# A change to a kernel

A Trainium2 kernel in Tile for eight cores. Each change is traced through the code before it is run; then its result is given, and at the end why.

## The inputs

From the reference program:

~~~python
D_MODEL = 2048
BATCH = 1
SEQ = 256
DEPTH = 2
CHUNK = 64
LN_EPS = 1e-5
ALPHA = (2 * DEPTH) ** 0.25
BETA = (8 * DEPTH) ** -0.25
N_EVEN = (DEPTH + 1) // 2
N_ODD = DEPTH // 2
CONV_CH = D_MODEL // 2
CONV_WIDTH = 31
HGRN_HEADS = 8
HGRN_DK = 128
HGRN_DV = (D_MODEL // 2) // HGRN_HEADS
HGRN_KDIM = HGRN_HEADS * HGRN_DK
HGRN_VDIM = HGRN_HEADS * HGRN_DV
FOX_HEADS = 8
FOX_DH = 128
FOX_WIDTH = FOX_HEADS * FOX_DH
FOX_QBLOCK = 128
CA_HEADS = 8
CA_DH = 128
CA_WIDTH = CA_HEADS * CA_DH
CA_LEFT_CHUNKS = 8
CA_BAND = (CA_LEFT_CHUNKS + 1) * CHUNK
REL_CLIP = 256
REL_TABLE = (CHUNK - 1) + REL_CLIP + 1
D_FF = 4 * D_MODEL
EVEN_IN = 2 * CONV_CH + 2 * HGRN_KDIM + 2 * HGRN_VDIM
ODD_IN = 3 * FOX_WIDTH + FOX_HEADS + 3 * CA_WIDTH
kernel_name = 'hybrid_conv_hgrn2_fox_chunkattn_trunk'
_drawn_inputs = setup_float32
def setup_float32(seed: int = 0) -> dict:
    key = jax.random.key(0)
    ks = jax.random.split(key, 19)
    f32 = jnp.float32
    def nrm(k, shape, scale):
        return scale * jax.random.normal(k, shape, f32)
    return {
        'x': nrm(ks[0], (BATCH, SEQ, D_MODEL), 1.0),
        'ev_w_in': nrm(ks[1], (N_EVEN, D_MODEL, EVEN_IN), D_MODEL ** -0.5),
        'ev_conv_w': nrm(ks[2], (N_EVEN, CONV_WIDTH, CONV_CH), CONV_WIDTH ** -0.5),
        'ev_conv_b': nrm(ks[3], (N_EVEN, CONV_CH), 0.02),
        'ev_conv_ln_g': 1.0 + nrm(ks[4], (N_EVEN, CONV_CH), 0.1),
        'ev_conv_ln_b': nrm(ks[5], (N_EVEN, CONV_CH), 0.02),
        'hgrn_lb_logits': nrm(ks[6], (N_EVEN + 1, HGRN_KDIM), 0.1),
        'ev_gnorm_g': 1.0 + nrm(ks[7], (N_EVEN, HGRN_VDIM), 0.1),
        'ev_w_out': nrm(ks[8], (N_EVEN, CONV_CH + HGRN_VDIM, D_MODEL), (CONV_CH + HGRN_VDIM) ** -0.5 * BETA),
        'od_w_in': nrm(ks[9], (N_ODD, D_MODEL, ODD_IN), D_MODEL ** -0.5),
        'fox_b_f': 3.0 + nrm(ks[10], (N_ODD, FOX_HEADS), 0.5),
        'rel_bias': nrm(ks[11], (N_ODD, CA_HEADS, REL_TABLE), 0.5),
        'od_w_out': nrm(ks[12], (N_ODD, FOX_WIDTH + CA_WIDTH, D_MODEL), (FOX_WIDTH + CA_WIDTH) ** -0.5 * BETA),
        'ln_mix_g': 1.0 + nrm(ks[13], (DEPTH, D_MODEL), 0.1),
        'ln_mix_b': nrm(ks[14], (DEPTH, D_MODEL), 0.02),
        'mlp_w1': nrm(ks[15], (DEPTH, D_MODEL, D_FF), D_MODEL ** -0.5),
        'mlp_w2': nrm(ks[16], (DEPTH, D_FF, D_MODEL), D_FF ** -0.5 * BETA),
        'ln_mlp_g': 1.0 + nrm(ks[17], (DEPTH, D_MODEL), 0.1),
        'ln_mlp_b': nrm(ks[18], (DEPTH, D_MODEL), 0.02),
    }
def setup_float32(seed=0):
    import zlib
    import numpy as np
    out = dict(_drawn_inputs(seed))
    spreads = {}
    factors = {'ev_conv_b': 8.0,
     'ev_conv_ln_g': 3.05,
     'ev_conv_ln_b': 8.0,
     'hgrn_lb_logits': 8.0,
     'ev_gnorm_g': 3.743,
     'fox_b_f': 36.92,
     'rel_bias': 3.23}
    for name, (base, spread) in spreads.items():
        noise = np.random.default_rng([zlib.crc32(name.encode()), seed]).standard_normal(out[name].shape)
        drawn = base * np.exp(spread * noise) if base else spread * noise
        out[name] = jnp.asarray(drawn.astype(out[name].dtype))
    for name, factor in factors.items():
        out[name] = (out[name] * factor).astype(out[name].dtype)
    return out
def setup_inputs():
    return {k: jnp.asarray(v).astype(jnp.bfloat16) for k, v in setup_float32(0).items()}
~~~

## The kernel

This version passes the check below.

~~~python
import numpy as np
import ml_dtypes
import concourse.bass as bass
from concourse import mybir
ALL = ("core_a", "core_b", "hbm")
G = [list(range(8))]
BF = mybir.dt.bfloat16
F32 = mybir.dt.float32
ACT = mybir.ActivationFunctionType
ALU = mybir.AluOpType
AX = mybir.AxisListType
ALPHA = 4.0 ** 0.25
EPS = 1e-5
NEG = -1e30
SCALE = 128 ** -0.5
LEVELS = (64, 32, 16, 8, 4, 2, 1)
def input_shard_spec():
    return {"mlp_w1": (None, None, ALL), "mlp_w2": (None, ALL, None)}
def _consts():
    i = np.arange(128)
    r, c = i[:, None], i[None, :]
    parts = {}
    parts["ident"] = (r == c)
    parts["inv"] = np.full((128, 128), 1.0 / 128)
    parts["inv2k"] = np.full((128, 128), 1.0 / 2048)
    late = {}
    late["ones"] = np.ones((128, 128))
    late["after"] = (r > c)
    late["sel8"] = (c % 8 == r)
    late["nsel"] = np.where((c[:, :1] * 0 + np.arange(256)[None, :]) // 128 == r, -1.0, 0.0)
    late["isca"] = (c >= 64) & (r >= 0)
    late["isfox"] = (c < 64) & (r >= 0)
    late["anti"] = (r + c == 127)
    late["tri"] = (r <= c)
    late["blk8"] = (r // 8 == c // 8) / 2048.0
    late["causal"] = np.where(c <= r, 0.0, NEG)
    late["chunk"] = np.where((r < 64) & (c >= 64), NEG, 0.0)
    m, msk = [], []
    for w in LEVELS:
        blk = c // (2 * w)
        mid = blk * 2 * w + w
        second = c >= mid
        m.append(np.where(second, (r >= mid) & (r <= c), (r > c) & (r < mid)))
        msk.append((r // (2 * w) == c // (2 * w)) & (r % (2 * w) < w) & (c % (2 * w) >= w))
    m.append(r <= c)
    msk.append(r == c)
    parts["M"] = np.concatenate(m, 1)
    parts["mask"] = np.concatenate(msk, 1)
    parts.update(late)
    off, cols, at = 0, [], {}
    for k, v in parts.items():
        at[k] = (off, v.shape[1])
        off += v.shape[1]
        cols.append(np.asarray(v, np.float32))
    return np.concatenate(cols, 1).astype(ml_dtypes.bfloat16), at
def kernel(tc, ins, outs):
    nc = tc.nc
    pid = nc.partition_id()
    ctab, at = _consts()
    ncol = ctab.shape[1]
    cdram = nc.inline_tensor(ctab, name="ctab")
    from contextlib import ExitStack
    with ExitStack() as es:
        es.enter_context(tc.manual_schedule(engines={mybir.EngineType.PE}))
        wp = es.enter_context(tc.sbuf_pool(name="wp", bufs=1))
        sp = es.enter_context(tc.sbuf_pool(name="sp", bufs=1))
        rp = es.enter_context(tc.sbuf_pool(name="rp", bufs=2))
        pp = es.enter_context(tc.psum_pool(name="pp", bufs=8))
        s0es = ExitStack()
        lp = [s0es.enter_context(tc.sbuf_pool(name="s0", bufs=1))]
        cnt = [0]
        def S(shape, dt, name):
            return sp.tile(shape, dt, name=name, tag=name)
        def T(shape, dt, name, bufs=1):
            cnt[0] += 1
            return lp[0].tile(shape, dt, name=f"{name}_{cnt[0]}", tag=name, bufs=bufs)
        def R(shape, dt, tag, bufs=2):
            cnt[0] += 1
            return rp.tile(shape, dt, name=f"{tag}_{cnt[0]}", tag=tag, bufs=bufs)
        def P(shape, dt=F32):
            cnt[0] += 1
            return pp.tile(shape, dt, name=f"ps_{cnt[0]}", tag="ps")
        def W(shape, tag, name):
            return wp.tile(shape, BF, name=name, tag=tag)
        mm = nc.tensor.matmul
        act = nc.scalar.activation
        v = nc.vector
        ld2 = nc.scalar.dma_start
        sync_dep = mybir.DependencyInfo(mybir.DependencyClass.Sync, mybir.DependencyReason.DATA)
        hist = []
        depth = [4]
        def ld(out, in_):
            i = nc.sync.dma_start(out=out, in_=in_)
            if len(hist) >= depth[0]:
                tc.add_manual_dep(i.ins, hist[-depth[0]].ins.name, sync_dep, reason="pace")
            hist.append(i)
            return i
        nc.scalar.preload_act_table_set("natural_log_exp_and_others")
        cst = S([128, ncol], BF, "cst")
        def C(k):
            o, n = at[k]
            return cst[:, o:o + n]
        wz = S([128, 128], BF, "wz")
        v.memset(wz[:], 0.0)
        rows = T([40, 128], BF, "rows")
        v.memset(rows[:], 0.0)
        xt = []
        for h in range(2):
            t = R([128, 2048], BF, "snd")
            xt.append(t)
            ld(out=t[:], in_=ins["x"][0, h * 128:(h + 1) * 128, :])
        e0, e1 = at["inv"][0], at["ones"][0]
        ld2(out=cst[:, 0:128], in_=cdram[:, 0:128])
        cw = ins["ev_conv_w"][0].rearrange("k (r c) -> k r c", r=8)
        ld2(out=rows[0:31, :], in_=cw[:, bass.ds(pid, 1), :].rearrange("k r c -> k (r c)"))
        for i, k in enumerate(("ev_conv_b", "ev_conv_ln_g", "ev_conv_ln_b", "ev_gnorm_g")):
            src = ins[k].rearrange("o (r c) -> o r c", r=8)
            ld2(out=rows[31 + i:32 + i, :], in_=src[:, bass.ds(pid, 1), :].rearrange("o r c -> o (r c)"))
        lbt = T([128, 2, 128], BF, "lbt")
        lbs = ins["hgrn_lb_logits"].rearrange("o (r c) -> o r c", r=8)
        for i in range(2):
            ld2(out=lbt[:, i, :], in_=lbs[i:i + 1, bass.ds(pid, 1), :].rearrange("o r c -> o (r c)").to_broadcast([128, 128]))
        lnrows = T([128, 128], BF, "lnrows")
        for i, k in enumerate(("ln_mix_g", "ln_mix_b", "ln_mlp_g", "ln_mlp_b")):
            ld2(out=lnrows[i * 32:(i + 1) * 32, :], in_=ins[k].rearrange("l (b p) -> (l b) p", p=128))
        lnf8 = S([8, 2, 256], BF, "lnf8")
        for i, k in enumerate(("ln_mlp_g", "ln_mlp_b")):
            ld2(out=lnf8[:, i, :], in_=ins[k][1:2, :].rearrange("o (b c) -> (o b) c", b=8))
        big = W([128, 16384], "A", "big0")
        def sub(o, n):
            return big[:, o * 2048:(o + n) * 2048].rearrange("p (j c) -> p j c", j=16)
        win0 = [sub(0, 1), sub(1, 1)]
        winfi = sub(2, 2)
        winq = sub(4, 1)
        wing = sub(5, 1)
        wsrc = ins["ev_w_in"][0].rearrange("(j p) (g r c) -> p j g r c", p=128, g=6, r=8)
        def wcol(g):
            return wsrc[:, :, g, bass.ds(pid, 1), :].rearrange("p j r c -> p j (r c)")
        for dst, g in ((win0[0], 0), (win0[1], 1), (winfi[:, :, 0:128], 3), (winfi[:, :, 128:256], 4), (winq, 2), (wing, 5)):
            for i in range(4):
                ld(out=dst[:, i * 4:i * 4 + 4, :], in_=wcol(g)[:, i * 4:i * 4 + 4, :])
            if g == 4:
                ld(out=cst[:, e0:e1], in_=cdram[:, e0:e1])
        def load_rows(src, t):
            s = src[0].rearrange("(s r p) c -> p s r c", s=2, r=8)
            for i in range(2):
                ld(out=t[:, i, :], in_=s[:, i, bass.ds(pid, 1), :].rearrange("p r c -> p (r c)"))
            return t
        def load_w1(l, tag):
            t = W([128, 16, 1024], tag, f"w1_{l}")
            s = ins["mlp_w1"][l].rearrange("(j p) c -> p j c", p=128)
            for c in range(0, 1024, 256):
                for j in range(0, 16, 4):
                    ld(out=t[:, j:j + 4, c:c + 256], in_=s[:, j:j + 4, c:c + 256])
            return t
        def load_w2(l, tag):
            t = W([128, 8, 2048], tag, f"w2_{l}")
            s = ins["mlp_w2"][l].rearrange("(j p) c -> p j c", p=128)
            for c in range(0, 2048, 512):
                for j in range(0, 8, 2):
                    ld(out=t[:, j:j + 2, c:c + 512], in_=s[:, j:j + 2, c:c + 512])
            return t
        ld(out=cst[:, e1:], in_=cdram[:, e1:])
        wout0 = load_rows(ins["ev_w_out"], big[:, 12288:16384].rearrange("p (i c) -> p i c", i=2))
        depth[0] = 3
        w1_0 = load_w1(0, "B")
        w2_0 = load_w2(0, "Cw")
        def warm(n):
            pw = P([128, 128])
            for _ in range(n):
                mm(pw[:], wz[:], wz[:], start=True, stop=True)
        ident = C("ident")
        warm(24)
        pt = P([128, 64], BF)
        nc.tensor.transpose(pt[:, 0:40], rows[:], cst[0:40, 0:40])
        cvec = S([128, 40], F32, "cvec")
        v.tensor_copy(cvec[:], pt[:, 0:40])
        conv_b, cln_g, cln_b, gno = (cvec[:, 31 + i:32 + i] for i in range(4))
        epst = S([128, 1], F32, "epst")
        v.memset(epst[:], EPS)
        ones8 = T([8, 128], F32, "ones8")
        v.memset(ones8[:], 1.0 / 1024)
        xT0 = [T([128, 16, 128], BF, f"xT0_{h}") for h in range(2)]
        for h in range(2):
            for q in range(4):
                pt = P([128, 512], BF)
                for b in range(4):
                    nc.tensor.transpose(pt[:, b * 128:(b + 1) * 128], xt[h][:, (q * 4 + b) * 128:(q * 4 + b + 1) * 128], ident)
                dst = xT0[h][:, q * 4:q * 4 + 4, :].rearrange("p b t -> p (b t)")
                if q % 2:
                    act(dst, pt[:], ACT.Copy)
                else:
                    v.tensor_copy(dst, pt[:])
        diag = T([128, 31, 128], BF, "diag")
        for k in range(31):
            eng = nc.gpsimd if k % 3 == 2 else v
            eng.tensor_scalar(diag[:, k, :], ident, cvec[:, k:k + 1], None, ALU.mult)
        lbd = T([128, 128], F32, "lbd")
        v.tensor_tensor(lbd[:], lbt[:, 1, :], lbt[:, 0, :], ALU.subtract)
        v.tensor_scalar(lbd[:], lbd[:], 40.0, None, ALU.min)
        act(lbd[:], lbd[:], ACT.Exp)
        lb = T([128, 128], F32, "lb")
        act(lb[:], lbd[:], ACT.Ln, bias=1.0)
        act(lb[:], lb[:], ACT.Exp, scale=-1.0)
        oml = T([128, 128], F32, "oml")
        v.tensor_tensor(oml[:], lbd[:], lb[:], ALU.mult)
        v.tensor_scalar(lb[:], lb[:], 1e-19, None, ALU.max)
        def proj_T(w, xT, dst):
            for j in range(16):
                mm(dst, w[:, j, :], xT[:, j, :], start=(j == 0), stop=(j == 15))
        def gated(dst, num, src, tag):
            e = T([128, 128], F32, tag, 3)
            v.tensor_scalar(e[:], src, -40.0, None, ALU.max)
            act(e[:], e[:], ACT.Exp, scale=-1.0)
            act(e[:], e[:], ACT.Ln, bias=1.0)
            act(e[:], e[:], ACT.Exp, scale=-1.0)
            v.tensor_tensor(dst, num, e[:], ALU.mult)
        hp = [T([128, 30 + 128], BF, f"hp{h}") for h in range(2)]
        v.memset(hp[0][:, 0:30], 0.0)
        mixT = [T([128, 2, 128], BF, f"mixT{h}") for h in range(2)]
        X = [dict(), dict()]
        def conv_in(h):
            pa = P([128, 128])
            proj_T(win0[0], xT0[h], pa[:])
            pg = P([128, 128])
            proj_T(win0[1], xT0[h], pg[:])
            gated(hp[h][:, 30:158], pa[:], pg[:], "sg")
            if h:
                v.tensor_copy(hp[1][:, 0:30], hp[0][:, 128:158])
        def conv_mm(h):
            pc = P([128, 128])
            for k in range(31):
                mm(pc[:], diag[:, k, :], hp[h][:, k:k + 128], start=(k == 0), stop=(k == 30))
            c2 = T([128, 2, 128], BF, f"cc{h}")
            cf = T([128, 128], F32, f"cf{h}")
            act(cf[:], pc[:], ACT.Identity, bias=conv_b)
            v.tensor_copy(c2[:, 0, :], cf[:])
            act(c2[:, 1, :], cf[:], ACT.Square)
            X[h].update(cf=cf, c2=c2)
        def conv_stat(h):
            pst = P([1, 256])
            mm(pst[:], wone[:, 0:1], X[h]["c2"][:].rearrange("p a t -> p (a t)"), start=True, stop=True)
            srow = T([1, 256], F32, f"srow{h}")
            v.tensor_copy(srow[:], pst[:])
            srec = T([8, 256], F32, f"srec{h}")
            with tc.collective(replica_groups=G, shared_outs=[srec[:]], sems=1, stream=('st', h)) as cc:
                (r,) = cc.sems
                inc = cc.remote_dma_broadcast_einops(srec[:], srow[:], remote_sem=r, repeat="R p f -> S (R p) f")
                cc.wait_inc(r, inc, acquire=[srec[:]])
            X[h]["srec"] = srec
        def conv_finish(h):
            pst = P([128, 256])
            mm(pst[:], ones8[:], X[h]["srec"][:], start=True, stop=True)
            m2 = T([128, 128], F32, "cm2", 2)
            act(m2[:], pst[:, 0:128], ACT.Square)
            z = T([128, 128], F32, "cz", 2)
            v.tensor_tensor(z[:], X[h]["cf"][:], pst[:, 0:128], ALU.subtract)
            v.tensor_tensor(m2[:], pst[:, 128:256], m2[:], ALU.subtract)
            act(m2[:], m2[:], ACT.Ln, bias=epst[:])
            act(m2[:], m2[:], ACT.Exp, scale=-0.5)
            v.scalar_tensor_tensor(z[:], z[:], cln_g, m2[:], ALU.mult, ALU.mult)
            v.tensor_scalar(z[:], z[:], cln_b, None, ALU.add)
            gated(mixT[h][:, 0, :], z[:], z[:], "cs")
        def fi_in(h):
            pf = P([128, 256])
            for j in range(16):
                mm(pf[:], xT0[h][:, j, :], winfi[:, j, :], start=(j == 0), stop=(j == 15))
            s = T([128, 128], F32, "fs", 2)
            gated(s[:], oml[:], pf[:, 0:128], "fe")
            f = T([128, 128], F32, "ff", 2)
            v.tensor_tensor(f[:], s[:], lb[:], ALU.add)
            act(f[:], f[:], ACT.Ln)
            t = T([128, 2, 128], BF, f"hl{h}")
            v.tensor_copy(t[:, 0, :], f[:])
            v.tensor_tensor(t[:, 1, :], f[:], t[:, 0, :], ALU.subtract)
            kt = T([128, 128], BF, f"ktok{h}")
            v.tensor_tensor(kt[:], oml[:], s[:], ALU.subtract)
            vt = T([128, 128], BF, f"vtok{h}")
            act(vt[:], pf[:, 128:256], ACT.Copy)
            X[h].update(hl=t, ktok=kt, vtok=vt)
        def kT_E(h):
            pk = P([128, 128], BF)
            nc.tensor.transpose(pk[:], X[h]["ktok"][:], ident)
            kk = T([128, 128], BF, f"kT{h}")
            v.tensor_copy(kk[:], pk[:])
            X[h]["kT"] = kk
            M = C("M")
            E = T([128, 8, 128], BF, f"E{h}")
            Ef = E[:].rearrange("p l t -> p (l t)")
            for c in range(2):
                n = 512 if (c == 0 or h == 1) else 384
                pe = P([128, 512])
                mm(pe[:, 0:n], X[h]["hl"][:, 0, :], M[:, c * 512:c * 512 + n], start=True, stop=False)
                mm(pe[:, 0:n], X[h]["hl"][:, 1, :], M[:, c * 512:c * 512 + n], start=False, stop=True)
                act(Ef[:, c * 512:c * 512 + n], pe[:, 0:n], ACT.Exp)
            X[h]["E"] = E
        def q_in(h):
            pq = P([128, 128])
            proj_T(winq, xT0[h], pq[:])
            t = T([128, 128], BF, f"qT{h}")
            gated(t[:], pq[:], pq[:], "sg")
            X[h]["qT"] = t
        def QK(h):
            nq = 8 if h else 7
            E = X[h]["E"]
            Q = T([128, 8, 128], BF, f"Q{h}")
            K = T([128, 7, 128], BF, f"K{h}")
            for l0, l1 in ((0, 4), (4, 8)):
                a, b = min(l1, nq), min(l1, 7)
                (nc.gpsimd if h and l0 == 0 else v).tensor_tensor(K[:, l0:b, :], E[:, l0:b, :], X[h]["kT"][:, None, :].to_broadcast([128, b - l0, 128]), ALU.mult)
                v.tensor_tensor(Q[:, l0:a, :], E[:, l0:a, :], X[h]["qT"][:, None, :].to_broadcast([128, a - l0, 128]), ALU.mult)
            X[h].update(Q=Q, K=K)
        def g_in(h):
            pq = P([128, 128])
            proj_T(wing, xT0[h], pq[:])
            t = T([128, 128], F32, f"gT{h}")
            gated(t[:], pq[:], pq[:], "sg")
            X[h]["gT"] = t
        def scores(h):
            Sm = T([128, 8, 128], BF, f"E{h}")
            Smf = Sm[:].rearrange("p l t -> p (l t)")
            for c in range(2):
                ps = P([128, 512])
                for l in range(4):
                    lv = c * 4 + l
                    if lv < 7:
                        mm(ps[:, l * 128:(l + 1) * 128], X[h]["K"][:, lv, :], X[h]["Q"][:, lv, :], start=True, stop=True)
                    else:
                        mm(ps[:, l * 128:(l + 1) * 128], X[h]["kT"][:], X[h]["qT"][:], start=True, stop=True)
                v.tensor_tensor(Smf[:, c * 512:(c + 1) * 512], ps[:], C("mask")[:, c * 512:(c + 1) * 512], ALU.mult)
            X[h]["Sm"] = Sm
        state = T([128, 128], BF, "state")
        def state_decay():
            pr = P([128, 128])
            mm(pr[:], C("after"), X[0]["hl"][:, 0, :], start=True, stop=False)
            mm(pr[:], C("after"), X[0]["hl"][:, 1, :], start=False, stop=True)
            er = T([128, 128], BF, "er")
            act(er[:], pr[:], ACT.Exp)
            v.tensor_tensor(er[:], er[:], X[0]["ktok"][:], ALU.mult)
            X[0]["er"] = er
        def state_mm():
            pst = P([128, 128])
            mm(pst[:], X[0]["er"][:], X[0]["vtok"][:], start=True, stop=True)
            act(state[:], pst[:], ACT.Copy)
        def hg_pv(h):
            po = P([128, 128])
            if h:
                mm(po[:], state[:], X[h]["Q"][:, 7, :], start=True, stop=False)
            for l in range(8):
                mm(po[:], X[h]["vtok"][:], X[h]["Sm"][:, l, :], start=(l == 0 and h == 0), stop=(l == 7))
            o2 = T([128, 128], BF, "o2", 2)
            act(o2[:], po[:], ACT.Square)
            X[h].update(po=po, o2=o2)
        def hg_norm(h):
            pm = P([128, 128])
            mm(pm[:], C("inv"), X[h]["o2"][:], start=True, stop=True)
            rs = T([128, 128], F32, "ors", 2)
            act(rs[:], pm[:], ACT.Ln, bias=epst[:])
            act(rs[:], rs[:], ACT.Exp, scale=-0.5)
            v.scalar_tensor_tensor(rs[:], rs[:], gno, X[h]["gT"][:], ALU.mult, ALU.mult)
            v.tensor_tensor(mixT[h][:, 1, :], X[h]["po"][:], rs[:], ALU.mult)
        ev_i = [0]
        def evac(dst, src, func=None):
            ev_i[0] += 1
            if ev_i[0] % 2:
                act(dst, src, ACT.Copy)
            else:
                v.tensor_copy(dst, src)
        snd, rcv, ys, x1, xg, hTs = ([None] * 2 for _ in range(6))
        def rows_out(h, lhs, w, nk, gs=range(4)):
            if gs[0] == 0:
                snd[h] = R([128, 8, 16, 16], BF, "snd")
            for gq in gs:
                po = P([128, 512])
                for b in range(4):
                    db = gq * 4 + b
                    for k in range(nk):
                        mm(po[:, b * 128:(b + 1) * 128], w[:, k, db * 128:(db + 1) * 128], lhs[:, k, :],
                           start=(k == 0), stop=(k == nk - 1))
                evac(snd[h][:, :, gq * 4:gq * 4 + 4, :].rearrange("p s b t -> p b s t"),
                     po[:].rearrange("p (b s t) -> p b s t", b=4, s=8))
            if gs[-1] == 3:
                rcv[h] = R([128, 8, 256], BF, "rcv")
                with tc.collective(replica_groups=G, shared_outs=[rcv[h][:]], sems=1, stream=('a', h)) as cc:
                    (r,) = cc.sems
                    inc = cc.remote_dma_broadcast_einops(rcv[h][:], snd[h][:].rearrange("p s b t -> p s (b t)"), remote_sem=r,
                                                         rearrange="R P S F -> S P R F")
                    cc.wait_inc(r, inc, acquire=[rcv[h][:]])
        def ln_sum(h, xo):
            ps = P([128, 256])
            for r in range(8):
                mm(ps[:], ident, rcv[h][:, r, :], start=(r == 0), stop=(r == 7))
            y = R([128, 16, 16], F32, "y")
            v.scalar_tensor_tensor(y[:].rearrange("p b t -> p (b t)"), xo[:].rearrange("p b t -> p (b t)"), ALPHA, ps[:], ALU.mult, ALU.add)
            yy = R([128, 16, 2, 16], BF, "yy")
            v.tensor_copy(yy[:, :, 0, :], y[:])
            act(yy[:, :, 1, :], y[:], ACT.Square)
            ys[h] = (y, yy)
        def ln_gather(h, gi, bi):
            y, yy = ys[h]
            pst = P([128, 32])
            for b in range(16):
                mm(pst[:], C("inv2k"), yy[:, b].rearrange("p s t -> p (s t)"), start=(b == 0), stop=(b == 15))
            mv = R([128, 32], F32, "mv")
            v.tensor_copy(mv[:], pst[:])
            rs = R([128, 16], F32, "rs")
            v.tensor_tensor(rs[:], mv[:, 0:16], mv[:, 0:16], ALU.mult)
            v.tensor_tensor(rs[:], mv[:, 16:32], rs[:], ALU.subtract)
            act(rs[:], rs[:], ACT.Ln, bias=epst[:])
            act(rs[:], rs[:], ACT.Exp, scale=-0.5)
            v.tensor_tensor(y[:], y[:], mv[:, None, 0:16].to_broadcast([128, 16, 16]), ALU.subtract)
            v.tensor_tensor(y[:], y[:], lnv[:, gi:gi + 16, None].to_broadcast([128, 16, 16]), ALU.mult)
            v.tensor_tensor(y[:], y[:], rs[:, None, :].to_broadcast([128, 16, 16]), ALU.mult)
            xb = R([128, 16, 16], BF, "xb")
            v.tensor_tensor(xb[:], y[:], lnv[:, bi:bi + 16, None].to_broadcast([128, 16, 16]), ALU.add)
            g = R([128, 8, 16, 16], BF, "xg")
            xgf = g[:].rearrange("p r b t -> p r (b t)")
            with tc.collective(replica_groups=G, shared_outs=[xgf], sems=1, stream=('g', h)) as cc:
                (r,) = cc.sems
                inc = cc.remote_dma_broadcast_einops(xgf, xb[:].rearrange("p b t -> p (b t)"), remote_sem=r, repeat="R p f -> S p R f")
                cc.wait_inc(r, inc, acquire=[xgf])
            xn = R([128, 16, 16], F32, "xn", bufs=4)
            v.tensor_tensor(xn[:], y[:], lnv[:, bi:bi + 16, None].to_broadcast([128, 16, 16]), ALU.add)
            x1[h], xg[h] = xn, g
        def w1_stage(h, w1, q):
            if q == 0:
                hTs[h] = R([128, 8, 128], BF, "hT")
            ph = P([128, 512])
            for b in range(4):
                cb = q * 4 + b
                for j in range(16):
                    mm(ph[:, b * 128:(b + 1) * 128], w1[:, j, cb * 128:(cb + 1) * 128], xg[h][:, :, j, :], start=(j == 0), stop=(j == 15))
            rl = R([128, 512], BF, "rl")
            act(rl[:], ph[:], ACT.Relu)
            v.tensor_tensor(hTs[h][:, q * 4:q * 4 + 4, :].rearrange("p b t -> p (b t)"), rl[:], rl[:], ALU.mult)
        wone = S([128, 8], BF, "wone")
        v.memset(wone[:], 1.0)
        conv_in(0)
        conv_in(1)
        conv_mm(0)
        fi_in(0)
        with tc.high_priority():
            conv_stat(0)
        conv_mm(1)
        q_in(0)
        kT_E(0)
        QK(0)
        with tc.high_priority():
            conv_stat(1)
        fi_in(1)
        with tc.high_priority():
            scores(0)
        g_in(0)
        with tc.high_priority():
            conv_finish(0)
            hg_pv(0)
        q_in(1)
        with tc.high_priority():
            hg_norm(0)
        kT_E(1)
        QK(1)
        g_in(1)
        conv_finish(1)
        state_decay()
        pt = P([128, 128], BF)
        nc.tensor.transpose(pt[:], lnrows[:], ident)
        lnv = S([128, 128], F32, "lnv")
        v.tensor_copy(lnv[:], pt[:])
        xown = []
        for h in range(2):
            t = R([128, 16, 16], F32, "xn", bufs=4)
            nc.gpsimd.tensor_copy(t[:], xT0[h][:, :, bass.ds(pid * 16, 16)])
            xown.append(t)
        with tc.high_priority():
            rows_out(0, mixT[0], wout0, 2)
        state_mm()
        scores(1)
        hg_pv(1)
        hg_norm(1)
        es.enter_context(tc.manual_schedule(engines={mybir.EngineType.DVE, mybir.EngineType.Activation}))
        ln_sum(0, xown[0])
        rows_out(1, mixT[1], wout0, 2, (0,))
        ln_gather(0, 0, 32)
        rows_out(1, mixT[1], wout0, 2, (1, 2, 3))
        s0es.close()
        lp[0] = es.enter_context(tc.sbuf_pool(name="s1", bufs=1, reuse_waits="tile"))
        od = ins["od_w_in"][0]
        why = "partition ids are below 8"
        half = nc.s_assert_within(pid >> 2, 0, 1, skip_runtime_bounds_check_because=why)
        quad = nc.s_assert_within(pid & 3, 0, 3, skip_runtime_bounds_check_because=why)
        col0 = nc.s_assert_within(pid * 256 + half * 2056, 0, 3848, skip_runtime_bounds_check_because=why)
        def odcol(base):
            s = od.rearrange("(j p) c -> p j c", p=128)
            return s[:, :, bass.ds(col0 + base, 256)]
        wf8 = T([128, 16, 8], BF, "wf8")
        nc.sync.dma_start(out=wf8[:], in_=od[:, 3072:3080].rearrange("(j p) c -> p j c", p=128))
        wqkv = [T([128, 16, 256], BF, f"wqkv{i}") for i in range(3)]
        for i in range(3):
            for k in range(4):
                ld(out=wqkv[i][:, k * 4:k * 4 + 4, :], in_=odcol(i * 1024)[:, k * 4:k * 4 + 4, :])
        bfb = T([2, 1], BF, "bfb")
        nc.sync.dma_start(out=bfb[:], in_=ins["fox_b_f"].rearrange("o c -> c o")[bass.ds(quad * 2, 2), :])
        flag = T([128, 4], BF, "flag")
        nc.sync.dma_start(out=flag[:, 0:1], in_=cdram[:, bass.ds(half * 64 + at["isca"][0], 1)])
        nc.sync.dma_start(out=flag[:, 1:2], in_=cdram[:, bass.ds(half * 64 + at["isfox"][0], 1)])
        msk1 = T([128, 128], BF, "msk1")
        nc.sync.dma_start(out=msk1[:], in_=cdram[:, bass.ds(half * 128 + at["causal"][0], 128)])
        H = T([128, 2, 2, 128], BF, "hank")
        nc.gpsimd.memset(H[:], 0.0)
        for k in range(2):
            rbh = ins["rel_bias"][0][bass.ds(quad * 2 + k, 1), :]
            def hankel(start, np_, n):
                a = rbh[:, start:start + n]
                return bass.AP(a.tensor, a.offset, [[1, np_], [1, n]])
            nc.sync.dma_start(out=H[:, k, 0, 64:128], in_=hankel(0, 128, 64))
            nc.sync.dma_start(out=H[64:128, k, 0, 0:64], in_=hankel(0, 64, 64))
            nc.sync.dma_start(out=H[:, k, 1, :], in_=hankel(64, 128, 128))
        wout1 = T([128, 2, 2048], BF, "wout1")
        wo = ins["od_w_out"][0].rearrange("(r i p) c -> p r i c", p=128, i=2)
        for i in range(2):
            ld(out=wout1[:, i, :], in_=wo[:, bass.ds(pid, 1), i, :].rearrange("p r c -> p (r c)"))
        w1_1 = load_w1(1, "A")
        w2_1 = load_w2(1, "B")
        warm(24)
        w1_stage(0, w1_0, 0)
        ln_sum(1, xown[1])
        w1_stage(0, w1_0, 1)
        ln_gather(1, 0, 32)
        rows_out(0, hTs[0], w2_0, 8)
        flagf = T([128, 2], F32, "flagf")
        v.tensor_copy(flagf[:], flag[:, 0:2])
        bf2 = T([2, 1], F32, "bf2")
        v.tensor_copy(bf2[:], bfb[:])
        wf2 = T([128, 16, 2], BF, "wf2")
        v.tensor_copy(wf2[:], wf8[:, :, bass.ds(quad * 2, 2)])
        v.tensor_scalar(H[:].rearrange("p a b c -> p (a b c)"), H[:].rearrange("p a b c -> p (a b c)"), flagf[:, 0:1], None, ALU.mult)
        nself = T([2, 2, 128], F32, "nself")
        v.tensor_scalar(nself[:].rearrange("p a t -> p (a t)"), cst[0:2, at["nsel"][0]:at["nsel"][0] + 256], flagf[0:2, 1:2], None, ALU.mult)
        w1_stage(1, w1_0, 0)
        ln_sum(0, x1[0])
        w1_stage(1, w1_0, 1)
        ln_gather(0, 64, 96)
        rows_out(1, hTs[1], w2_0, 8)
        qk = [T([128, 4, 128], BF, f"qk{h}") for h in range(2)]
        vT = [T([128, 2, 128], BF, f"vT{h}") for h in range(2)]
        vv = [T([128, 2, 128], BF, f"vv{h}") for h in range(2)]
        Fr = [T([2, 128], F32, f"Fr{h}") for h in range(2)]
        mix1 = [T([128, 2, 128], BF, f"mix1{h}") for h in range(2)]
        def f_in(h):
            pf = P([2, 128])
            for j in range(16):
                mm(pf[:], wf2[:, j, :], xg[h][:, :, j, :], start=(j == 0), stop=(j == 15))
            e = T([2, 128], F32, "fe1", 2)
            act(e[:], pf[:], ACT.Abs, bias=bf2[:])
            act(e[:], e[:], ACT.Exp, scale=-1.0)
            act(e[:], e[:], ACT.Ln, bias=1.0)
            z = T([2, 128], F32, "fz1", 2)
            v.tensor_scalar(z[:], pf[:], bf2[:], 0.0, ALU.add, ALU.min)
            v.tensor_tensor_scan(Fr[h][:], z[:], e[:], Fr[0][:, 127:128] if h else 0.0, ALU.add, ALU.subtract)
        def qk_in(h, gs):
            if gs[0] == 0:
                X[h]["pq"] = P([128, 512])
            pq = X[h]["pq"]
            for g in gs:
                for j in range(16):
                    mm(pq[:, g * 128:(g + 1) * 128], wqkv[g // 2][:, j, (g % 2) * 128:(g % 2 + 1) * 128], xg[h][:, :, j, :],
                       start=(j == 0), stop=(j == 15))
                if g == 1:
                    act(qk[h][:, 0:2, :].rearrange("p a t -> p (a t)"), pq[:, 0:256], ACT.Copy, scale=SCALE)
                if g == 3:
                    v.tensor_copy(qk[h][:, 2:4, :].rearrange("p a t -> p (a t)"), pq[:, 256:512])
        def v_in(h):
            pv = P([128, 256])
            for a in range(2):
                for j in range(16):
                    mm(pv[:, a * 128:(a + 1) * 128], wqkv[2][:, j, a * 128:(a + 1) * 128], xg[h][:, :, j, :], start=(j == 0), stop=(j == 15))
            act(vT[h][:].rearrange("p a t -> p (a t)"), pv[:], ACT.Copy)
        def v_tr(h):
            pv = P([128, 2, 128], BF)
            for a in range(2):
                nc.tensor.transpose(pv[:, a, :], vT[h][:, a, :], ident)
            act(vv[h][:], pv[:], ACT.Copy)
        def attn_scores(h):
            n = 128 * (h + 1)
            mx = T([128, 2], F32, "mx", 2)
            X[h]["mx"] = mx
            for a in range(2):
                ps = P([128, 256])
                X[h][f"ps{a}"] = ps
                for kb in range(h + 1):
                    o = ps[:, kb * 128:(kb + 1) * 128]
                    mm(o, H[:, a, h - kb, :], C("anti"), start=True, stop=False)
                    if kb == h:
                        mm(o, ident, msk1[:], start=False, stop=False)
                    mm(o, qk[h][:, a, :], qk[kb][:, 2 + a, :], start=False, stop=False)
                    mm(o, nself[:, a, :], Fr[kb][:], start=False, stop=True)
                v.tensor_reduce(mx[:, a:a + 1], ps[:, 0:n], AX.X, ALU.max)
                v.tensor_scalar(mx[:, a:a + 1], mx[:, a:a + 1], -1.0, None, ALU.mult)
        def softmax(h):
            n = 128 * (h + 1)
            mx = X[h]["mx"]
            sm = T([128, 2], F32, "sm", 2)
            p = T([128, 2, 256], BF, "p", 2)
            for a in range(2):
                act(p[:, a, 0:n], X[h][f"ps{a}"][:, 0:n], ACT.Exp, bias=mx[:, a:a + 1], accum_out=sm[:, a:a + 1])
            for a in range(2):
                v.reciprocal(sm[:, a:a + 1], sm[:, a:a + 1])
                v.tensor_scalar(p[:, a, 0:n], p[:, a, 0:n], sm[:, a:a + 1], None, ALU.mult)
            X[h]["p"] = p
        def attn_T(h):
            n = 128 * (h + 1)
            p = X[h]["p"]
            pT = P([128, 2, 256], BF)
            pTs = T([128, 2, 256], BF, "pTs", 2)
            for a in range(2):
                for kb in range(h + 1):
                    nc.tensor.transpose(pT[:, a, kb * 128:(kb + 1) * 128], p[:, a, kb * 128:(kb + 1) * 128], ident)
                v.tensor_copy(pTs[:, a, 0:n], pT[:, a, 0:n])
            X[h]["pTs"] = pTs
        def attn_pv(h):
            pTs = X[h]["pTs"]
            for a in range(2):
                po = P([128, 128])
                for kb in range(h + 1):
                    mm(po[:], vv[kb][:, a, :], pTs[:, a, kb * 128:(kb + 1) * 128], start=(kb == 0), stop=(kb == h))
                if a:
                    v.tensor_copy(mix1[h][:, a, :], po[:])
                else:
                    act(mix1[h][:, a, :], po[:], ACT.Copy)
        lnf = S([128, 2, 256], BF, "lnf")
        plf = P([128, 512])
        mm(plf[:], cst[0:8, at["sel8"][0]:at["sel8"][0] + 128], lnf8[:].rearrange("p a c -> p (a c)"), start=True, stop=True)
        act(lnf[:].rearrange("p a c -> p (a c)"), plf[:], ACT.Copy)
        identf = S([128, 128], F32, "identf")
        nc.gpsimd.tensor_copy(identf[:], ident)
        blkf = S([128, 128], F32, "blkf")
        nc.gpsimd.tensor_copy(blkf[:], C("blk8"))
        f_in(0)
        qk_in(0, (0, 1, 2))
        ln_sum(1, x1[1])
        qk_in(0, (3,))
        ln_gather(1, 64, 96)
        attn_scores(0)
        softmax(0)
        v_in(0)
        v_tr(0)
        attn_T(0)
        attn_pv(0)
        rows_out(0, mix1[0], wout1, 2)
        f_in(1)
        qk_in(1, range(4))
        ln_sum(0, x1[0])
        attn_scores(1)
        ln_gather(0, 16, 48)
        v_in(1)
        softmax(1)
        v_tr(1)
        warm(8)
        attn_T(1)
        attn_pv(1)
        rows_out(1, mix1[1], wout1, 2)
        def w2_tok(h, cs):
            if cs[0] == 0:
                snd[h] = R([128, 2048], BF, "snd")
            sn = snd[h]
            for c in cs:
                po = P([128, 512])
                for k in range(8):
                    mm(po[:], hTs[h][:, k, :], w2_1[:, k, c * 512:(c + 1) * 512], start=(k == 0), stop=(k == 7))
                evac(sn[:, c * 512:(c + 1) * 512], po[:])
            if cs[-1] == 3:
                rc = R([128, 8, 256], BF, "rcv")
                with tc.collective(replica_groups=G, shared_outs=[rc[:]], sems=1, stream=('a', h)) as cc:
                    (r,) = cc.sems
                    inc = cc.remote_dma_broadcast_einops(rc[:], sn[:], remote_sem=r, rearrange="R (S a) (b c) -> S (a b) R c",
                                                         sizes={"a": 16, "b": 8, "c": 256})
                    cc.wait_inc(r, inc, acquire=[rc[:]])
                rcv[h] = rc
        def resid(h):
            xc = R([128, 2, 16, 8], F32, "xc")
            nc.gpsimd.tensor_copy(xc[:], x1[h][:].rearrange("p (b h) t -> p h t b", h=2))
            pr = P([128, 256])
            for q in range(2):
                nc.tensor.transpose(pr[:, q * 128:(q + 1) * 128], xc[:, q].rearrange("p t b -> p (t b)"), identf[:])
            res = R([128, 256], F32, "res")
            act(res[:], pr[:], ACT.Copy, scale=ALPHA)
            X[h]["res"] = res
        def fin_sum(h):
            ps = P([128, 256])
            for r in range(8):
                mm(ps[:], ident, rcv[h][:, r, :], start=(r == 0), stop=(r == 7))
            y = R([128, 256], F32, "fy")
            st = R([128, 2], F32, "fst")
            v.tensor_tensor(y[:], ps[:], X[h]["res"][:], ALU.add)
            junk = R([128, 256], BF, "junk")
            act(junk[:], y[:], ACT.Square, accum_out=st[:, 1:2])
            v.tensor_reduce(st[:, 0:1], y[:], AX.X, ALU.add)
            X[h].update(fy=y, st=st)
        def fin_out(h):
            y, st = X[h]["fy"], X[h]["st"]
            pm = P([128, 2])
            mm(pm[:], blkf[:], st[:], start=True, stop=True)
            mv = R([128, 2], F32, "fmv")
            v.tensor_copy(mv[:], pm[:])
            rs = R([128, 1], F32, "frs")
            v.tensor_tensor(rs[:], mv[:, 0:1], mv[:, 0:1], ALU.mult)
            v.tensor_tensor(rs[:], mv[:, 1:2], rs[:], ALU.subtract)
            act(rs[:], rs[:], ACT.Ln, bias=epst[:])
            act(rs[:], rs[:], ACT.Exp, scale=-0.5)
            v.scalar_tensor_tensor(y[:], y[:], mv[:, 0:1], lnf[:, 0, :], ALU.subtract, ALU.mult)
            yb = R([128, 256], BF, "yb")
            v.scalar_tensor_tensor(yb[:], y[:], rs[:], lnf[:, 1, :], ALU.mult, ALU.add)
            og = R([128, 8, 256], BF, "rcv")
            with tc.collective(replica_groups=G, shared_outs=[og[:]], sems=1, stream=('g', h)) as cc:
                (r,) = cc.sems
                inc = cc.remote_dma_broadcast_einops(og[:], yb[:], remote_sem=r, repeat="R p f -> S p R f")
                cc.wait_inc(r, inc, acquire=[og[:]])
            ov = outs[0][0, h * 128:(h + 1) * 128, :].rearrange("(r a) (b c) -> (a b) r c", r=8, b=8)
            nc.sync.dma_start(out=ov, in_=og[:])
        w1_stage(0, w1_1, 0)
        ln_sum(1, x1[1])
        w1_stage(0, w1_1, 1)
        ln_gather(1, 16, 48)
        w2_tok(0, range(4))
        resid(0)
        w1_stage(1, w1_1, 0)
        fin_sum(0)
        w1_stage(1, w1_1, 1)
        fin_out(0)
        resid(1)
        w2_tok(1, range(4))
        warm(40)
        fin_sum(1)
        fin_out(1)
~~~

## The check

Each version is built for the chip and then run in the instruction-level simulator with its race detector on. The run must end, and the outputs must be finite and agree with the reference within bounds. A version can fail by a data race, a semaphore race, a deadlock, NaN or inf, wrong values, a read of memory that it has not written, or a refusal by the build. The simulator fills memory that was never written with NaN and refuses most reads of bytes that still belong to an earlier tile. Tile gives a tile its slot at its first write; tiles of one tag take their slots in the order in which the code first writes them, while other ready work may be reordered; a deadlock over slots is found when the kernel is built.

## Change 1, to the kernel above

~~~diff
--- before.py
+++ after.py
@@ -170,12 +170,7 @@
             for _ in range(n):
                 mm(pw[:], wz[:], wz[:], start=True, stop=True)
         ident = C("ident")
-        warm(24)
-        pt = P([128, 64], BF)
-        nc.tensor.transpose(pt[:, 0:40], rows[:], cst[0:40, 0:40])
-        cvec = S([128, 40], F32, "cvec")
-        v.tensor_copy(cvec[:], pt[:, 0:40])
-        conv_b, cln_g, cln_b, gno = (cvec[:, 31 + i:32 + i] for i in range(4))
+        warm(40)
         epst = S([128, 1], F32, "epst")
         v.memset(epst[:], EPS)
         ones8 = T([8, 128], F32, "ones8")
@@ -191,6 +186,11 @@
                     act(dst, pt[:], ACT.Copy)
                 else:
                     v.tensor_copy(dst, pt[:])
+        pt = P([128, 64], BF)
+        nc.tensor.transpose(pt[:, 0:40], rows[:], cst[0:40, 0:40])
+        cvec = S([128, 40], F32, "cvec")
+        v.tensor_copy(cvec[:], pt[:, 0:40])
+        conv_b, cln_g, cln_b, gno = (cvec[:, 31 + i:32 + i] for i in range(4))
         diag = T([128, 31, 128], BF, "diag")
         for k in range(31):
             eng = nc.gpsimd if k % 3 == 2 else v
@@ -372,11 +372,12 @@
                 snd[h] = R([128, 8, 16, 16], BF, "snd")
             for gq in gs:
                 po = P([128, 512])
-                for b in range(4):
-                    db = gq * 4 + b
-                    for k in range(nk):
-                        mm(po[:, b * 128:(b + 1) * 128], w[:, k, db * 128:(db + 1) * 128], lhs[:, k, :],
-                           start=(k == 0), stop=(k == nk - 1))
+                for ks in ((0, 1, 2, 3), (4, 5, 6, 7)) if nk == 8 and gq == 0 else (range(nk),):
+                    for b in range(4):
+                        db = gq * 4 + b
+                        for k in ks:
+                            mm(po[:, b * 128:(b + 1) * 128], w[:, k, db * 128:(db + 1) * 128], lhs[:, k, :],
+                               start=(k == 0), stop=(k == nk - 1))
                 evac(snd[h][:, :, gq * 4:gq * 4 + 4, :].rearrange("p s b t -> p b s t"),
                      po[:].rearrange("p (b s t) -> p b s t", b=4, s=8))
             if gs[-1] == 3:
@@ -386,10 +387,17 @@
                     inc = cc.remote_dma_broadcast_einops(rcv[h][:], snd[h][:].rearrange("p s b t -> p s (b t)"), remote_sem=r,
                                                          rearrange="R P S F -> S P R F")
                     cc.wait_inc(r, inc, acquire=[rcv[h][:]])
-        def ln_sum(h, xo):
-            ps = P([128, 256])
-            for r in range(8):
-                mm(ps[:], ident, rcv[h][:, r, :], start=(r == 0), stop=(r == 7))
+        def sum8(h, dve):
+            if dve:
+                ps = R([128, 256], F32, "sum8", bufs=1)
+                v.tensor_reduce(ps[:], rcv[h][:].rearrange("p r f -> p f r"), AX.X, ALU.add)
+            else:
+                ps = P([128, 256])
+                for r in range(8):
+                    mm(ps[:], ident, rcv[h][:, r, :], start=(r == 0), stop=(r == 7))
+            return ps
+        def ln_sum(h, xo, dve=False):
+            ps = sum8(h, dve)
             y = R([128, 16, 16], F32, "y")
             v.scalar_tensor_tensor(y[:].rearrange("p b t -> p (b t)"), xo[:].rearrange("p b t -> p (b t)"), ALPHA, ps[:], ALU.mult, ALU.add)
             yy = R([128, 16, 2, 16], BF, "yy")
@@ -494,10 +502,6 @@
             return s[:, :, bass.ds(col0 + base, 256)]
         wf8 = T([128, 16, 8], BF, "wf8")
         nc.sync.dma_start(out=wf8[:], in_=od[:, 3072:3080].rearrange("(j p) c -> p j c", p=128))
-        wqkv = [T([128, 16, 256], BF, f"wqkv{i}") for i in range(3)]
-        for i in range(3):
-            for k in range(4):
-                ld(out=wqkv[i][:, k * 4:k * 4 + 4, :], in_=odcol(i * 1024)[:, k * 4:k * 4 + 4, :])
         bfb = T([2, 1], BF, "bfb")
         nc.sync.dma_start(out=bfb[:], in_=ins["fox_b_f"].rearrange("o c -> c o")[bass.ds(quad * 2, 2), :])
         flag = T([128, 4], BF, "flag")
@@ -515,6 +519,10 @@
             nc.sync.dma_start(out=H[:, k, 0, 64:128], in_=hankel(0, 128, 64))
             nc.sync.dma_start(out=H[64:128, k, 0, 0:64], in_=hankel(0, 64, 64))
             nc.sync.dma_start(out=H[:, k, 1, :], in_=hankel(64, 128, 128))
+        wqkv = [T([128, 16, 256], BF, f"wqkv{i}") for i in range(3)]
+        for i in range(3):
+            for k in range(4):
+                ld(out=wqkv[i][:, k * 4:k * 4 + 4, :], in_=odcol(i * 1024)[:, k * 4:k * 4 + 4, :])
         wout1 = T([128, 2, 2048], BF, "wout1")
         wo = ins["od_w_out"][0].rearrange("(r i p) c -> p r i c", p=128, i=2)
         for i in range(2):
@@ -523,10 +531,14 @@
         w2_1 = load_w2(1, "B")
         warm(24)
         w1_stage(0, w1_0, 0)
-        ln_sum(1, xown[1])
+        ln_sum(1, xown[1], True)
         w1_stage(0, w1_0, 1)
         ln_gather(1, 0, 32)
         rows_out(0, hTs[0], w2_0, 8)
+        w1_stage(1, w1_0, 0)
+        ln_sum(0, x1[0], True)
+        w1_stage(1, w1_0, 1)
+        ln_gather(0, 64, 96)
         flagf = T([128, 2], F32, "flagf")
         v.tensor_copy(flagf[:], flag[:, 0:2])
         bf2 = T([2, 1], F32, "bf2")
@@ -536,10 +548,6 @@
         v.tensor_scalar(H[:].rearrange("p a b c -> p (a b c)"), H[:].rearrange("p a b c -> p (a b c)"), flagf[:, 0:1], None, ALU.mult)
         nself = T([2, 2, 128], F32, "nself")
         v.tensor_scalar(nself[:].rearrange("p a t -> p (a t)"), cst[0:2, at["nsel"][0]:at["nsel"][0] + 256], flagf[0:2, 1:2], None, ALU.mult)
-        w1_stage(1, w1_0, 0)
-        ln_sum(0, x1[0])
-        w1_stage(1, w1_0, 1)
-        ln_gather(0, 64, 96)
         rows_out(1, hTs[1], w2_0, 8)
         qk = [T([128, 4, 128], BF, f"qk{h}") for h in range(2)]
         vT = [T([128, 2, 128], BF, f"vT{h}") for h in range(2)]
@@ -558,17 +566,17 @@
             v.tensor_scalar(z[:], pf[:], bf2[:], 0.0, ALU.add, ALU.min)
             v.tensor_tensor_scan(Fr[h][:], z[:], e[:], Fr[0][:, 127:128] if h else 0.0, ALU.add, ALU.subtract)
         def qk_in(h, gs):
-            if gs[0] == 0:
-                X[h]["pq"] = P([128, 512])
-            pq = X[h]["pq"]
             for g in gs:
+                if g % 2 == 0:
+                    X[h]["pq"] = P([128, 256])
+                pq = X[h]["pq"]
                 for j in range(16):
-                    mm(pq[:, g * 128:(g + 1) * 128], wqkv[g // 2][:, j, (g % 2) * 128:(g % 2 + 1) * 128], xg[h][:, :, j, :],
+                    mm(pq[:, (g % 2) * 128:(g % 2 + 1) * 128], wqkv[g // 2][:, j, (g % 2) * 128:(g % 2 + 1) * 128], xg[h][:, :, j, :],
                        start=(j == 0), stop=(j == 15))
                 if g == 1:
-                    act(qk[h][:, 0:2, :].rearrange("p a t -> p (a t)"), pq[:, 0:256], ACT.Copy, scale=SCALE)
+                    act(qk[h][:, 0:2, :].rearrange("p a t -> p (a t)"), pq[:], ACT.Copy, scale=SCALE)
                 if g == 3:
-                    v.tensor_copy(qk[h][:, 2:4, :].rearrange("p a t -> p (a t)"), pq[:, 256:512])
+                    act(qk[h][:, 2:4, :].rearrange("p a t -> p (a t)"), pq[:], ACT.Copy)
         def v_in(h):
             pv = P([128, 256])
             for a in range(2):
@@ -636,10 +644,11 @@
         blkf = S([128, 128], F32, "blkf")
         nc.gpsimd.tensor_copy(blkf[:], C("blk8"))
         f_in(0)
-        qk_in(0, (0, 1, 2))
+        qk_in(0, (0, 1))
         ln_sum(1, x1[1])
+        qk_in(0, (2,))
+        ln_gather(1, 64, 96)
         qk_in(0, (3,))
-        ln_gather(1, 64, 96)
         attn_scores(0)
         softmax(0)
         v_in(0)
@@ -648,14 +657,15 @@
         attn_pv(0)
         rows_out(0, mix1[0], wout1, 2)
         f_in(1)
-        qk_in(1, range(4))
+        qk_in(1, (0, 1))
         ln_sum(0, x1[0])
+        qk_in(1, (2,))
+        ln_gather(0, 16, 48)
+        qk_in(1, (3,))
         attn_scores(1)
-        ln_gather(0, 16, 48)
+        softmax(1)
         v_in(1)
-        softmax(1)
         v_tr(1)
-        warm(8)
         attn_T(1)
         attn_pv(1)
         rows_out(1, mix1[1], wout1, 2)
@@ -685,10 +695,8 @@
             res = R([128, 256], F32, "res")
             act(res[:], pr[:], ACT.Copy, scale=ALPHA)
             X[h]["res"] = res
-        def fin_sum(h):
-            ps = P([128, 256])
-            for r in range(8):
-                mm(ps[:], ident, rcv[h][:, r, :], start=(r == 0), stop=(r == 7))
+        def fin_sum(h, dve=False):
+            ps = sum8(h, dve)
             y = R([128, 256], F32, "fy")
             st = R([128, 2], F32, "fst")
             v.tensor_tensor(y[:], ps[:], X[h]["res"][:], ALU.add)
@@ -718,13 +726,13 @@
             ov = outs[0][0, h * 128:(h + 1) * 128, :].rearrange("(r a) (b c) -> (a b) r c", r=8, b=8)
             nc.sync.dma_start(out=ov, in_=og[:])
         w1_stage(0, w1_1, 0)
-        ln_sum(1, x1[1])
+        ln_sum(1, x1[1], True)
         w1_stage(0, w1_1, 1)
         ln_gather(1, 16, 48)
         w2_tok(0, range(4))
         resid(0)
         w1_stage(1, w1_1, 0)
-        fin_sum(0)
+        fin_sum(0, True)
         w1_stage(1, w1_1, 1)
         fin_out(0)
         resid(1)
~~~

### Trace

1. The diff in order.
 - `warm(24)` becomes `warm(40)`; the `rows` transpose and `cvec` copy move behind the `xT0` transposes (tag "ps").
 - `rows_out`: for `nk == 8 and gq == 0`, the k loop is split in halves outside the b loop (one PSUM tile `po`).
 - New `sum8`: PE sum into PSUM, or a DVE reduce into tag "sum8" (rp, bufs=1, 1 KiB); `ln_sum` and `fin_sum` take `dve`.
 - `wqkv` loads move behind the Hankel loads.
 - `w1_stage(1, w1_0, ...)`, `ln_sum(0, x1[0], True)` and `ln_gather(0, 64, 96)` move ahead of `flagf` through `nself`.
 - `qk_in`: one [128, 256] tile per pair of g; the k half is evacuated by ScalarE.
 - `qk_in`, `ln_gather`, `softmax` and `v_in` calls are reordered; `warm(8)` goes.
 - Two later sums, `ln_sum(1, x1[1], True)` and `fin_sum(0, True)`, go to DVE.

2. Is `cvec` read before it is written? Its first readers are the `diag` loop and later `conv_b`, all written behind the moved `v.tensor_copy(cvec[:], pt[:, 0:40])`. The transpose reads `rows`, written by memset and DMAs, and `cst[0:40, 0:40]`, within the first load of columns 0 to 127. No xT0 line uses `cvec`. The extra 16 warm matmuls write `pw`, read by nobody. Ordering here stays with the tile dependencies.

3. `rows_out` with `nk = 8`, the calls on `w2_0`. Do the four column groups survive the split? `po` is [128, 512] F32, 2048 bytes, exactly one bank, on all four quadrants. For `gq = 0` the outer loop is `ks = (0,1,2,3)`, then `(4,5,6,7)`.
 - First half, b=0: k=0 has `start=True` and clears the bank's bits, then writes columns 0 to 127 and sets them; k=1,2,3 add. Columns 0 to 127 hold a sum of four terms.
 - First half, b=1: k=0 again has `start=True`. The Trainium skill's PSUM page says such a matmul clears written-bits over the whole 2 KiB bank on each quadrant written, though not data. So the bits of columns 0 to 127 are now clear.
 - b=2 and b=3 do the same. After b=3, only columns 384 to 511 have set bits.
 - Second half, b=0, k=4: `start=False`, bits clear, so it overwrites columns 0 to 127 and sets the bits. k=5,6,7 add. The result is the sum over k=4..7; k=0..3 is gone.
 - b=1 and b=2 go the same way. b=3 finds its bits set and adds k=4..7 to k=0..3, giving the right sum.
 Three of the four blocks for gq=0 (db = 0, 1, 2) lose half of their contraction.

4. Could another line spare those groups? In the old order b was outside k, so each group ended before the next `start`. Here no memset or second tile stands between, and PE is under `manual_schedule`; the same page says matmuls complete in program order. `evac` copies `po` into `snd[h]` after the last matmul. The lost terms therefore enter the exchange on every core, for h=0 and h=1. For `nk = 2`, and for gq 1 to 3, `(range(nk),)` leaves the old order, and those sums are intact.

5. How large is the loss? The 8 terms cover this core's 1024 hidden columns, and `mlp_w2` is sharded over the cores. Every core drops k=0..3 for model columns 0 to 383, so half of the hidden sum is missing there in layer 0's MLP output. The values are finite; the following norm and layer 1 spread the error over the tokens' outputs.

6. `sum8` on DVE: is the operand legal and written? `rcv[h][:].rearrange("p r f -> p f r")` is [128, 256, 8], reduced over the last axis to [128, 256] F32 in SBUF. The input is bf16 in SBUF and the output is F32, so nothing is narrowed. The bytes come from the collective, whose `wait_inc` acquires `rcv[h]`. The bufs=1 slot is freed by the DVE reader just behind it (`y`), so DVE order cannot wait on a later DVE line.

7. Does 1 KiB still fit? By tags, wp is 98304 bytes, sp about 12000, rp 48704 + 1024 = 49728. s0 is about 53632, s1 about 47936. With s0 in full the total is 213664, against 224 KiB less 16 KiB of scratch, about 208 KiB. But sum8 is first written after `s0es.close()`, as are xc, res, fy, junk and yb, and a tile takes its slot at first write. Beside s1 the sum is 207968, which fits. A pool reserved whole from its opening would exceed by about 800 bytes; the printed lines do not show that reservation, so a refusal stays only possible.

8. Moves around `nself`: `wf2`, `H` and `nself` are still written before `f_in(0)` and `attn_scores(0)`. `w1_stage(1, w1_0, 0)` needs `xg[1]`, gathered above; `ln_sum(0)` needs the exchange from `rows_out(0)`, also above. No cycle forms.

9. `qk_in`: g=0 and g=2 each take a fresh tile; g=1 and g=3 use it, including the separate `(3,)` call, since `X[h]["pq"]` is kept. Groups at 0:128 and 128:256 run to completion one after the other, so a second `start` harms nothing. Eight banks cover pq, the sum and statistics tiles, and two score tiles. `softmax(1)` precedes `v_in(1)` but reads only `ps0`, `ps1` and `mx`.

10. `wqkv` loads are written before `qk_in` reads them; the moved block changes the queue position. `rc`/`og` order on tag "rcv" is unchanged.

11. Forecast: the certain fault is step 3, met on every schedule in both layer-0 MLP output sums; a space refusal is weaker. Finite but wrong values are expected.

Verdict before the run: it gives wrong values (chance of passing: 4 in 100).

### Result

The version was refused by the build.

~~~text
ValueError: Not enough space for pool "s0" with 52.375 kb per partition, max_allocated=0 in MemoryType.SB. There was 51.5625 kb per partition left
Pool allocated at kernel.py:78
~~~

## Trying a fix

The message gives pool "s0" 52.375 kb per partition, 53632 bytes, with 51.5625 kb, 52800 bytes, left: 832 short. `rp` is open beside `s0`, and the change adds the 1024-byte tag "sum8" to it, so step 7's whole reservation is real. Without that tag 53824 bytes are left, which hold `s0`. All `dve=True` calls follow `s0es.close()`. A repair can put "sum8" in space absent while `s0` is open; `T` then draws from `s1`, with room there, while shrinking `s0` would touch unrelated tiles. Step 3 names a second fault: later `start` matmuls clear the bits of unfinished groups in one bank of `po`. Each split group needs its own bank, which keeps the two halves of k and complete groups.

~~~diff
--- before.py
+++ after.py
@@ -372,11 +372,20 @@
                 snd[h] = R([128, 8, 16, 16], BF, "snd")
             for gq in gs:
+                if nk == 8 and gq == 0:
+                    pbs = [P([128, 128]) for _ in range(4)]
+                    for ks in ((0, 1, 2, 3), (4, 5, 6, 7)):
+                        for b in range(4):
+                            for k in ks:
+                                mm(pbs[b][:], w[:, k, b * 128:(b + 1) * 128], lhs[:, k, :],
+                                   start=(k == 0), stop=(k == nk - 1))
+                    for b in range(4):
+                        evac(snd[h][:, :, b, :], pbs[b][:].rearrange("p (s t) -> p s t", s=8))
+                    continue
                 po = P([128, 512])
-                for ks in ((0, 1, 2, 3), (4, 5, 6, 7)) if nk == 8 and gq == 0 else (range(nk),):
-                    for b in range(4):
-                        db = gq * 4 + b
-                        for k in ks:
-                            mm(po[:, b * 128:(b + 1) * 128], w[:, k, db * 128:(db + 1) * 128], lhs[:, k, :],
-                               start=(k == 0), stop=(k == nk - 1))
+                for b in range(4):
+                    db = gq * 4 + b
+                    for k in range(nk):
+                        mm(po[:, b * 128:(b + 1) * 128], w[:, k, db * 128:(db + 1) * 128], lhs[:, k, :],
+                           start=(k == 0), stop=(k == nk - 1))
                 evac(snd[h][:, :, gq * 4:gq * 4 + 4, :].rearrange("p s b t -> p b s t"),
                      po[:].rearrange("p (b s t) -> p b s t", b=4, s=8))
@@ -390,5 +399,5 @@
         def sum8(h, dve):
             if dve:
-                ps = R([128, 256], F32, "sum8", bufs=1)
+                ps = T([128, 256], F32, "sum8")
                 v.tensor_reduce(ps[:], rcv[h][:].rearrange("p r f -> p f r"), AX.X, ALU.add)
             else:
~~~

`rp` returns to its old size, leaving 192 bytes beside `s0`. By step 7's count `s1` grows from 47936 to 48960 bytes, within the space `s0` frees. Four of the eight "ps" slots are open in the split, and every earlier holder has its readers written before it, so no slot cycle is expected. Each bank holds one group, so no `start` clears another's bits. The remaining risk is a fault that the refusal hid in the reordered lines or in the reuse of `s0`'s bytes. Chance of passing: 87 in 100.

The patched version passed the check.

The run confirms that the kernel builds with "sum8" in `s1` and that its outputs agree with the reference; it was not run on a chip. The patch cures the space fault and keeps the DVE sums and the split of k. It gives up the single tile and single `evac` for `gq == 0`, using four banks and four copies. The wrong sums of step 3 were never run, and neither hunk was tested alone.

## Why change 1 failed

A pool is refused as a whole, when the sum of all its tags exceeds what the open pools leave. The rule comes from the message: the s0 size equals that sum, and the shortfall is smaller than the new tag, which is therefore already counted. Before the change, a margin of 192 bytes protected these lines.

The second fault is read from the Trainium skill's PSUM page, not from a run: groups open at once in the same bank and quadrant cannot each use `start`. The old loop ended each group before the next began. A bank for each split group is one cure, not the only one: on a chip, by the same page, one bank also serves if `start` stands only on the first matmul issued there, since the groups write disjoint columns.

On a chip. The build refuses this version, so no program exists and nothing reaches a chip.

The trace in hindsight. Step 7 went wrong. It formed the right comparison, 213664 against about 208 KiB, and then set it aside: "sum8 is first written after `s0es.close()`" and "a tile takes its slot at first write". It let the timing of a slot inside a pool govern the space that the pool reserves. The sum was already over.

A total over the limit that depends on an unproved reading should have outranked a fault that shows only when the kernel runs, because a refusal comes first. Step 11 ranked them the other way. Step 3's reading of the written-bits agrees with the skill page, but no run shows it: the build stopped first, and the patched version gives each split group its own bank.

To carry over. When a change adds a tag to a pool that stays open beside other pools, add the full size of every tag of all open pools, including tags first written later, and rank an overrun as a build refusal ahead of any run-time fault.
